# A change to a kernel

A Trainium2 kernel in raw Bass. Each change is traced through the code before it is run; then its result is given, and at the end why.

## The inputs

From the reference program:

~~~python
D_MODEL = 1024
BATCH = 1
SEQ = 1024
DEPTH = 1
HEAD_DIM = 64
BLK = 128
CONV_CH = D_MODEL // 4
CONV_K = 31
SWA_HEADS = 4
SWA_KV_HEADS = 2
SWA_WINDOW = 128
RET_HEADS = 4
RET_QK = 64
RET_V = 128
NSA_HEADS = 4
NSA_CMP_LEN = 32
NSA_CMP_STRIDE = 16
NSA_CMP_HIDDEN = 256
NSA_SLC_LEN = 64
NSA_TOPN = 8
NSA_WINDOW = 512
NSA_FORCE = 1e4
N_EXPERTS = 64
TOP_K = 6
N_GROUPS = 8
TOPK_GROUPS = 4
D_EXPERT = D_MODEL // 4
ROUTE_SCALE = 2.5
MOE_BLK = 128
N_BRANCH = 4
ALPHA = (2 * DEPTH) ** 0.25
BETA = (8 * DEPTH) ** -0.25
LN_EPS = 1e-5
NEG_INF = -1e30
IN_WIDTHS = (
    2 * CONV_CH,
    SWA_HEADS * HEAD_DIM, SWA_KV_HEADS * HEAD_DIM, SWA_KV_HEADS * HEAD_DIM,
    RET_HEADS * RET_QK, RET_HEADS * RET_QK, RET_HEADS * RET_V, RET_HEADS * RET_V,
    NSA_HEADS * HEAD_DIM,
    HEAD_DIM, HEAD_DIM, HEAD_DIM, HEAD_DIM, HEAD_DIM, HEAD_DIM,
    3 * NSA_HEADS,
    N_BRANCH * D_MODEL,
)
kernel_name = 'hybrid_conv_swa_retention_nsa_moe_deepnorm'
~~~

The reference program's inputs, by name, type and shape:

~~~text
x: float32 [1, 1024, 1024]
w_in: float32 [1, 1024, 7308]
conv_dw: float32 [1, 31, 256]
conv_db: float32 [1, 256]
conv_ln_g: float32 [1, 256]
conv_ln_b: float32 [1, 256]
swa_sink: float32 [1, 4]
ret_gn_g: float32 [1, 512]
ret_gn_b: float32 [1, 512]
nsa_pe_k: float32 [1, 32, 64]
nsa_w1_k: float32 [1, 2048, 256]
nsa_w2_k: float32 [1, 256, 64]
nsa_pe_v: float32 [1, 32, 64]
nsa_w1_v: float32 [1, 2048, 256]
nsa_w2_v: float32 [1, 256, 64]
p_conv: float32 [1, 256, 1024]
p_swa: float32 [1, 256, 1024]
p_ret: float32 [1, 512, 1024]
p_nsa: float32 [1, 256, 1024]
w_out: float32 [1, 1024, 1024]
ln1_g: float32 [1, 1024]
ln1_b: float32 [1, 1024]
router_w: float32 [1, 64, 1024]
router_b: float32 [1, 64]
moe_wg: float32 [1, 64, 1024, 256]
moe_wu: float32 [1, 64, 1024, 256]
moe_wd: float32 [1, 64, 256, 1024]
sh_wg: float32 [1, 1024, 256]
sh_wu: float32 [1, 1024, 256]
sh_wd: float32 [1, 256, 1024]
ln2_g: float32 [1, 1024]
ln2_b: float32 [1, 1024]
~~~

## The kernel

This version passes the check below. Parts that the changes do not touch are left out, as marked.

~~~python
from contextlib import ExitStack
# ... lines 2 to 8 stand in the diff
S = 1024
KD = D // P
NT = S // P
HALF = 512
CONV_K, CONV_C = 31, 2
DH = 64
NCMP, CMP_LEN, CMP_STRIDE, CMP_HID = 63, 32, 16, 256
NSLC, SLC = 16, 64
E, NG, TOPG, TOPK, FE = 64, 8, 4, 6, 256
EG = E // NG
ALPHA = float(2 ** 0.25)
EPS = 1e-5
ROUTE = 2.5
# ... lines 22 to 25 left out
MAXB = 128
IN_NAMES = ['x', 'w_in', 'conv_dw', 'conv_db', 'conv_ln_g', 'conv_ln_b', 'swa_sink', 'ret_gn_g', 'ret_gn_b',
            'nsa_pe_k', 'nsa_w1_k', 'nsa_w2_k', 'nsa_pe_v', 'nsa_w1_v', 'nsa_w2_v', 'p_conv', 'p_swa', 'p_ret',
            'p_nsa', 'w_out', 'ln1_g', 'ln1_b', 'router_w', 'router_b', 'moe_wg', 'moe_wu', 'moe_wd',
# ... lines 30 to 32 left out
def constants():
# ... lines 34 to 49 left out
    t, jj = q[:, :, None] + P * n, np.arange(NSLC)[None, None, :]
# ... lines 51 to 53 left out
    out['imp_set'] = np.where(forced, 1e4, np.where(jj > cur, -1.0, 0.0)).reshape(P, -1)
    lg = np.log1p(-(2.0 ** (-5.0 - np.arange(4))))
    k, qq = np.arange(P)[:, None], np.arange(P)[None, :]
    out['decay'] = np.stack([np.where(qq >= k, 0.125 * np.exp(lg[h] * np.maximum(qq - k, 0)), 0) for h in range(4)],
                            1).reshape(P, -1)
    xi = np.exp(lg[:, None] * (np.arange(P) + 1.0)[None, :])
    out['xi'] = np.stack([np.repeat(xi[2 * p:2 * p + 2], 64, 0) for p in range(2)], 1).reshape(P, -1)
    out['zeta'] = (0.125 * np.exp(lg[:, None] * (P - 1 - np.arange(P))[None, :])).T
    cd = np.exp(lg * P)
    out['chunk_decay'] = np.stack([np.repeat(cd[2 * p:2 * p + 2], 64) for p in range(2)], 1)
    out['mean_conv'] = np.full((P, P), 1.0 / (CONV_C * P))
    return {k: np.ascontiguousarray(v, dtype=np.float32) for k, v in out.items()}
def constants_moe():
    r = np.arange(P)[:, None]
    out = {}
    out['ident'] = np.eye(P)
# ... lines 70 to 80 stand in the diff
def packed(tables):
    at, offs = 0, {}
    for k, v in tables.items():
        offs[k] = (at, v.shape[1])
        at += v.shape[1]
    return np.concatenate(list(tables.values()), 1), offs
def chunk_list():
# ... lines 88 to 95 left out
    gates = [('merge', (j, b), one(O_MG + b * D + j * P)) for j in range(KD) for b in range(4)]
# ... lines 97 to 202 left out
def bcast(ap, axis, n):
    ap = ap.unsqueeze(axis)
    shape = list(ap.shape)
    shape[axis] = n
    return ap.broadcast_to(shape)
class Order:
    def __init__(self, eng, sem):
        self.eng, self.sem, self.n = eng, sem, 0
    def after(self, ins):
        self.n += 1
        ins.then_inc(self.sem, 1)
        self.eng.wait_ge(self.sem, self.n)
def mixers(nc, d, c_ap, c_at, yt, gates, sem):
    with ExitStack() as ctx:
        def sb(name, shape, dt=F32):
            return ctx.enter_context(nc.sbuf_tensor(name, shape, dt))
        cst = sb('a_const', [P, c_ap.shape[1]])
        def const(name):
            at, width = c_at[name]
            return cst[:, at:at + width]
        ident = const('ident')
# ... lines 224 to 247 left out
        bank = [ctx.enter_context(nc.psum_tensor(f'a_bank{i}', [P, HALF], F32)) for i in range(8)]
# ... lines 249 to 259 left out
        RET = [dict(v=view(r, 0, 2, S), g=view(r, 2048, 2, S), q=view(r, 4096, S), k=view(r, 5120, S),
# ... lines 261 to 319 left out
        def _(sp):
            for h in range(2):
                sp.dma_start(x_nat[:, 4 * h:4 * h + 4, :],
                             d['x'][0, h * HALF:(h + 1) * HALF, :].rearrange('(n p) d -> p n d', p=P)).then_inc(x_in[h], 16)
# ... lines 324 to 334 left out
        def _(pool):
# ... lines 336 to 344 left out
            pool.dma_start(sink8[:, :], d['swa_sink'].broadcast_to([P, 4])).then_inc(small_in, 16)
            pool.dma_start(gn_g[:, :, :], d['ret_gn_g'].broadcast_to([P, 512]).rearrange('p (a b) -> p a b', b=P)).then_inc(gn_in, 16)
            pool.dma_start(gn_b[:, :, :], d['ret_gn_b'].broadcast_to([P, 512]).rearrange('p (a b) -> p a b', b=P)).then_inc(gn_in, 16)
# ... lines 348 to 375 left out
        def _(pe):
            def quarter(q):
                c, h, part = q // 4, q // 2 % 2, q % 2
# ... lines 379 to 398 left out
            for item in SCHEDULE:
# ... lines 400 to 429 left out
                elif what == 'ret_a':
                    pair, n = item[1:]
                    i = NT * pair + n
                    s, R, blk = i % 2, RET[pair], slice(n * P, (n + 1) * P)
# ... lines 434 to 445 left out
                    for e in range(2):
                        rows = slice(64 * e, 64 * e + 64)
# ... lines 448 to 450 left out
                elif what == 'ret_b':
# ... lines 452 to 463 left out
                    for e in range(2):
                        rows = slice(64 * e, 64 * e + 64)
# ... lines 466 to 499 left out
                elif what == 'hidden':
                    pe.wait_ge(w1_in, 32)
                    pe.wait_ge(z_ready, 2)
                    for kv in range(2):
                        rows = slice(64 * kv, 64 * kv + 64)
# ... lines 505 to 519 left out
                elif what == 'cmp_score':
# ... lines 521 to 524 left out
                    for h in range(4):
                        rows = slice(64 * (h % 2), 64 * (h % 2) + 64)
# ... lines 527 to 530 left out
                elif what == 'score':
# ... lines 532 to 535 left out
                    if un['kind'] == 'swa':
# ... lines 537 to 539 left out
                        rows, qs, keys = slice(64 * (h // 2), 64 * (h // 2) + 64), swa_q[:, h % 2], swa_k
                    else:
                        if u == len(SWA):
                            pe.wait_ge(cmax_done, NT)
                        rows, qs = slice(64 * (h % 2), 64 * (h % 2) + 64), nsa_q[:, h // 2]
                        keys = k_win if un['kind'] == 'win' else k_slc
                    L = un['nb'] * P
# ... lines 547 to 551 left out
                elif what == 'pv':
# ... lines 553 to 556 left out
                    rows = slice(64 * (h % 2), 64 * (h % 2) + 64)
# ... lines 558 to 573 left out
        def _(act):
            order = Order(act, act_order)
            stored = [0, 0]
            def split(c):
# ... lines 578 to 580 left out
                act.activation(w_hi[:, c % 2, :, :], w_raw[:, c % 2, :, :], ACT.Copy).then_inc(w_hi_ready, 1)
# ... lines 582 to 607 left out
            for item in SCHEDULE:
# ... lines 609 to 632 left out
                elif what == 'ret_a':
# ... lines 634 to 640 left out
                    act.activation(RET[pair]['g'][:, :, n * P:(n + 1) * P],
                                   T[:, 2 * P:4 * P].rearrange('p (e c) -> p e c', e=2), ACT.Copy).then_inc(ret_v_out, 1)
# ... lines 643 to 648 left out
                elif what == 'fill':
# ... lines 650 to 674 left out
                    act.activation(out, src, ACT.Copy).then_inc(fill_out, 1)
# ... lines 676 to 703 left out
                elif what == 'compress':
                    act.wait_ge(cmp_done, 1)
                    act.activation(k_cmp[:, 0:NCMP], bank[3][:, 0:NCMP], ACT.Copy)
                    act.activation(v_cmp[0:NCMP, :], bank[4][0:NCMP, 0:DH], ACT.Copy).then_inc(cmp_out, 1)
# ... lines 708 to 714 left out
        def _(dve):
            order = Order(dve, dve_order)
            def split(c):
                dve.wait_ge(w_hi_ready, c + 1)
                dve.tensor_tensor(w_lo[:, c % 2, :, :], w_raw[:, c % 2, :, :], w_hi[:, c % 2, :, :].bitcast(F32),
                                  ALU.subtract).then_inc(w_lo_ready, 1)
# ... lines 721 to 725 left out
            for item in SCHEDULE:
# ... lines 727 to 731 left out
                elif what == 'xt':
# ... lines 733 to 736 left out
                    dve.tensor_tensor(x_lo[:, k, cols], bank[2 + g % 4][:, :], x_hi[:, k, cols].bitcast(F32),
                                      ALU.subtract).then_inc(x_lo_ready, 1)
                elif what == 'conv_h':
# ... lines 740 to 744 left out
                    for c in range(2):
                        body = conv_h[:, c, CONV_K - 1:]
# ... lines 747 to 773 left out
                elif what == 'conv_out':
                    dve.wait_ge(conv_th, 1)
                    dve.wait_ge(conv_norm, 1)
                    dve.scalar_tensor_tensor(conv_y, conv_gate, 1.0, conv_y, ALU.add, ALU.mult).then_inc(conv_fin, 1)
                elif what == 'ret_a':
# ... lines 779 to 790 left out
                    dve.tensor_tensor(q_xi[:, s, :], R['q'][:, n * P:(n + 1) * P],
                                      const('xi')[:, pair * P:(pair + 1) * P], ALU.mult).then_inc(ret_mid, 1)
                elif what == 'ret_b':
                    pair, n = item[1:]
                    i = NT * pair + n
                    R, O = RET[pair], bank[4 + 3 * (i % 2)]
# ... lines 797 to 800 left out
                    else:
                        for e in range(2):
                            rows = slice(64 * e, 64 * e + 64)
# ... lines 804 to 810 left out
                elif what == 'ret_norm':
                    pair = item[1]
                    R = RET[pair]
# ... lines 814 to 822 left out
                    for e in range(2):
                        for n in range(NT):
                            j, blk = e * NT + n, R['v'][:, e, n * P:(n + 1) * P]
# ... lines 826 to 843 left out
                elif what == 'soft':
# ... lines 845 to 848 left out
                    table = {'swa': const('dist_swa'), 'win': const('dist_win'), 'sel': dist_n[:, 0:L]}[kind]
                    table = table[:, table.shape[1] - L:]
# ... lines 851 to 882 left out
                elif what == 'fill' and item[2] == 'pe':
                    dve.wait_ge(fill_out, item[1] + 1)
                    src = kcvc.rearrange('p (i l) -> p l i', l=CMP_STRIDE)
                    for part in range(2):
                        rows = slice(CMP_STRIDE * part, CMP_STRIDE * (part + 1))
                        dve.tensor_tensor(z_cmp[:, rows, 0:NCMP], src[:, :, part:part + NCMP],
                                          bcast(pe_t[:, rows], 2, NCMP), ALU.add).then_inc(z_ready, 1)
                elif what == 'cmp_score':
# ... lines 891 to 903 left out
                    dve.tensor_tensor(t, t, bcast(c_max[:, :], 2, NCMP), ALU.subtract).then_inc(cmax_done, 1)
# ... lines 905 to 921 left out
                    dve.tensor_tensor(t, t, bcast(gate_n[:, n, 0:4], 2, NCMP), ALU.mult).then_inc(csoft_done, 1)
CMP_FILL = next(item[1] for item in SCHEDULE if item[0] == 'fill' and item[2] == 'cmp')
def merge_and_project(nc, d, yt, gates, x1d, x1_n, x1_t, logits, scratch, sem):
    SPLIT = [(0, 2), (2, 4), (4, 8), (8, 10)]
    with ExitStack() as ctx:
        def sb(name, shape, dt=F32):
            return ctx.enter_context(nc.sbuf_tensor(name, shape, dt))
# ... lines 929 to 936 left out
        ident, eps = sb('b_ident', [P, P]), sb('b_eps', [P, 1])
        bank = [ctx.enter_context(nc.psum_tensor(f'b_bank{i}', [P, HALF], F32)) for i in range(8)]
# ... lines 939 to 947 left out
        def _(sp):
            sp.dma_start(ident[:, :], d['ident']).then_inc(id_in, 16)
            sp.dma_start(r_nat[:, :], d['router_w'][0]).then_inc(id_in, 16)
            for j in range(KD):
# ... lines 952 to 963 left out
                if j == 1:
                    sp.dma_start(w_out[:, :, :], d['w_out'][0].rearrange('(k p) n -> p k n', p=P)).then_inc(wo_in, 16)
                    sp.dma_start(g1[:, :], d['ln1_g'].broadcast_to([P, D])).then_inc(ln_in, 16)
                    sp.dma_start(b1[:, :], d['ln1_b'].broadcast_to([P, D])).then_inc(ln_in, 16)
            for t in range(NT):
# ... lines 969 to 971 left out
                if t >= 2:
                    sp.wait_ge(x1_done, t - 1)
                    sp.dma_start(x1d[(t - 2) * P:(t - 1) * P, :], x1_n[:, t - 2, :]).then_inc(x1_stored, 16)
            for t in (NT - 2, NT - 1):
                sp.wait_ge(x1_done, t + 1)
                sp.dma_start(x1d[t * P:(t + 1) * P, :], x1_n[:, t, :]).then_inc(x1_stored, 16)
            sp.wait_ge(x1_stored, 16 * NT)
        @block.tensor
        def _(pe):
# ... lines 981 to 1004 left out
            pe.wait_ge(half_merged, 2 * KD)
# ... lines 1006 to 1023 left out
        def _(act):
            act.wait_ge(r_tr, 1)
            act.activation(r_t[:, :, :], bank[7][:, :].rearrange('p (k e) -> p k e', e=E), ACT.Copy).then_inc(r_ready, 1)
            act.wait_ge(eps_set, 1)
            def scaled(t):
                act.wait_ge(x_in[t % 2], 16 * (t // 2 + 1))
                act.activation(x_row[:, t % 2, :], x_row[:, t % 2, :], ACT.Copy, scale=ALPHA).then_inc(xa_ready, 1)
# ... lines 1031 to 1046 left out
        def _(dve):
# ... lines 1048 to 1064 left out
            dve.wait_ge(half_merged, 2 * KD)
            dve.wait_ge(ln_in, 32)
            for t in range(NT):
                s, row = t % 2, x1_n[:, t, :]
# ... lines 1069 to 1076 left out
                for h in range(2):
                    ins = dve.bn_stats(stats[:, s, h, :], x1_n[:, t, h * HALF:(h + 1) * HALF])
# ... lines 1079 to 1082 left out
                order.after(dve.tensor_scalar(row, row, mv[:, s, 0:1], sd[:, s:s + 1], ALU.subtract, ALU.mult))
                order.after(dve.tensor_tensor(row, row, g1[:, :], ALU.mult))
                dve.tensor_tensor(row, row, b1[:, :], ALU.add).then_inc(x1_done, 1)
def experts(nc, d, c_ap, c_at, x1d, acc, x1_n, x1_t, scores, scratch, out, sem):
    with ExitStack() as ctx:
        def sb(name, shape, dt=F32):
            return ctx.enter_context(nc.sbuf_tensor(name, shape, dt))
        cst = sb('e_const', [P, c_ap.shape[1]])
        def const(name):
            at, width = c_at[name]
            return cst[:, at:at + width]
        ident = const('ident')
        w_gu, w_d = sb('w_gu', [P, 2, 2, KD, FE]), sb('w_d', [P, 2, 2, D])
        s_gu, s_d = sb('s_gu', [P, KD, 2 * FE]), sb('s_d', [P, 2, D])
# ... lines 1097 to 1103 stand in the diff
        cand, cut = r3(4, E + 2), r3(6, E + 2)
        mask, run = r3(8), r3(9)
        gate_w, cmp8 = r3(10), r4(11)
        gs, keep = sb('gs', [P, NT, NG]), sb('keep', [P, NT, NG])
        top = sb('top', [P, NT, 8])
# ... lines 1109 to 1129 stand in the diff
        s_gu_done, s_silu, s_h, s_ht, s_ht_out, s_down, s_y, s_acc_ready, s_a_order, s_p_order = (
            sem(n) for n in ('s_gu_done', 's_silu', 's_h', 's_ht', 's_ht_out', 's_down', 's_y', 's_acc_ready',
                             's_a_order', 's_p_order'))
# ... lines 1133 to 1141 stand in the diff
        block = ctx.enter_context(nc.Block())
        CREDIT = ((gu_done, 2), (h_ready, 2), (ht_done, 2), (down_done, 2), (y_act, 1), (y_dve, 1), (xt_done, 1),
# ... lines 1144 to 1150 stand in the diff
        def _(sp):
            sp.dma_start(cst[:, :], c_ap).then_inc(in_const, 16)
            sp.dma_start(rb[:, :], d['router_b'].broadcast_to([P, E])).then_inc(rb_in, 16)
# ... lines 1154 to 1178 stand in the diff
                sp.wait_ge(row_done, t + 1)
                sp.dma_start(out[0, t * P:(t + 1) * P, :], rows2[:, t, :]).then_inc(out_stored, 16)
            sp.wait_ge(out_stored, 16 * NT)
        @block.gpsimd
        def _(pool):
# ... lines 1184 to 1190 stand in the diff
                if t >= 2:
                    pool.wait_ge(s_ht, t - 1)
                pool.tensor_tensor(hidden[:, s, :], silu[:, s, :], u_sb[:, s, :], ALU.mult).then_inc(s_h, 1)
                pool.wait_ge(s_y, t + 1)
                pool.tensor_tensor(s_acc[:, s, :], s_acc[:, s, :], s_row[:, s, :], ALU.add).then_inc(s_acc_ready, 1)
                pool.wait_ge(s_acc_ready, t + 1)
# ... lines 1197 to 1226 stand in the diff
            pe.wait_ge(sh_in, 48)
            def shared_up(t):
                s = t % 2
                if t >= 2:
                    pe.wait_ge(s_silu, t - 1)
                for k in range(KD):
                    ins = pe.matmul(bank[s][:, :], x1_t[:, k, t * P:(t + 1) * P], s_gu[:, k, :], start=k == 0, stop=k == KD - 1)
                ins.then_inc(s_gu_done, 1)
            def shared_down(t):
# ... lines 1236 to 1239 left out
                for j in range(2):
                    ins = pe.transpose(bank[4][:, j * P:(j + 1) * P], hidden[:, s, j * P:(j + 1) * P], ident)
# ... lines 1242 to 1251 left out
            for t in range(NT):
# ... lines 1253 to 1255 left out
                if t == 4:
                    pe.wait_ge(mask_done, 1)
                    for n in range(NT):
                        o = bank[6][:, n * E:(n + 1) * E]
                        pe.matmul(o, const('before'), mask[:, n, :], start=True, stop=n == 0)
                        if n:
                            pe.matmul(o, const('ones'), run[:, n - 1, :], start=False, stop=True)
                    pe.matmul(bank[7][:, 0:E], const('ones'), run[:, NT - 1, :], start=True, stop=True).then_inc(pos_done, 1)
                if t == 5:
                    pe.wait_ge(ek_done, 1)
                    for i in range(2):
                        pe.matmul(bank[5][0:1, i * MAXB:(i + 1) * MAXB], ek[:, i:i + 1], ident, start=True, stop=True)
                    pe.matmul(bank[5][0:1, 2 * MAXB:2 * MAXB + 1], ek[:, 2:3], const('ones')[:, 0:1], start=True,
                              stop=True).then_inc(tab_done, 1)
# ... lines 1270 to 1326 stand in the diff
                s = t % 2
                act.wait_ge(s_gu_done, t + 1)
                if t >= 2:
                    act.wait_ge(s_h, t - 1)
                act.activation(silu[:, s, :], bank[s][:, 0:FE], ACT.Silu)
                act.activation(u_sb[:, s, :], bank[s][:, FE:2 * FE], ACT.Copy).then_inc(s_silu, 1)
                act.wait_ge(s_ht, t + 1)
                if t:
                    act.wait_ge(s_down, t)
# ... lines 1336 to 1343 stand in the diff
                act.wait_ge(s_down, t + 1)
                for h in range(2):
# ... lines 1346 to 1373 stand in the diff
                act.activation(sd[:, t % 2:t % 2 + 1], mv[:, t % 2, 1:2], ACT.Sqrt, bias=eps[:, 0:1]).then_inc(sd_done2, 1)
        @block.vector
        def _(dve):
            order = Order(dve, d_order)
            X = order.after
            dve.memset(eps[:, :], EPS).then_inc(eps_set2, 1)
            dve.wait_ge(in_const, 16)
            dve.wait_ge(rb_in, 16)
            X(dve.tensor_tensor(biased, scores[:, :, :], bcast(rb[:, :], 1, NT), ALU.add))
# ... lines 1383 to 1386 left out
            X(dve.tensor_tensor(gs[:, :, :], t8[:, :, :, 0], t8[:, :, :, 1], ALU.add))
            other, own = bcast(gs[:, :, :], 2, NG), bcast(gs[:, :, :], 3, NG)
            X(dve.tensor_tensor(t_gt, other, own, ALU.is_gt))
            X(dve.tensor_tensor(t_ge, other, own, ALU.is_ge))
            X(dve.tensor_tensor(t_ge, t_ge, t_gt, ALU.subtract))
            X(dve.tensor_tensor(t_ge.rearrange('p n g h -> p n (g h)'), t_ge.rearrange('p n g h -> p n (g h)'),
                                bcast(const('lower'), 1, NT), ALU.mult))
            X(dve.tensor_tensor(t_gt, t_gt, t_ge, ALU.add))
# ... lines 1395 to 1402 left out
            X(dve.tensor_scalar(gs[:, :, :], keep[:, :, :], 1e30, -1e30, ALU.mult, ALU.add))
            for n in range(NT):
                ins = dve.tensor_tensor(cand[:, n, 0:E].rearrange('p (g h) -> p g h', g=NG),
                                        cand[:, n, 0:E].rearrange('p (g h) -> p g h', g=NG), bcast(gs[:, n, :], 2, EG),
                                        ALU.add)
            X(ins)
            for n in range(NT):
                ins = dve.max(top[:, n, :], cand[:, n, 0:E])
# ... lines 1411 to 1415 left out
            X(dve.tensor_scalar(mask, cut[:, :, 0:E], -3e38, None, ALU.is_equal))
            X(dve.tensor_copy(run[:, 0, :], mask[:, 0, :]))
            for n in range(1, NT):
                ins = dve.tensor_tensor(run[:, n, :], run[:, n - 1, :], mask[:, n, :], ALU.add)
                if n < NT - 1:
                    X(ins)
            ins.then_inc(mask_done, 1)
            X(dve.tensor_tensor(gate_w, scores[:, :, :], mask, ALU.mult))
# ... lines 1424 to 1431 stand in the diff
            X(dve.tensor_tensor(pos[:, :, :], pos[:, :, :], mask, ALU.mult))
            dve.tensor_scalar(pos[:, :, :], pos[:, :, :], -4096.0, None, ALU.add)
            c8 = cmp8.rearrange('p n g h -> p (n g) h')
            X(dve.tensor_copy(le[:, :], bank[7][:, 0:E]))
            X(dve.tensor_tensor(c8, bcast(le[:, :], 2, 8), bcast(const('steps'), 1, E), ALU.is_gt))
            X(dve.reduce_sum(n_blk[:, :], c8, AX.X))
            X(dve.memset(end_blk[:, :], 1.0))
            X(dve.tensor_tensor_scan(le[:, :], end_blk[:, :], n_blk[:, :], 0.0, ALU.mult, ALU.add))
            X(dve.tensor_scalar(end_blk[:, :], le[:, :], const('row'), None, ALU.is_le))
            X(dve.reduce_sum(ek[:, 0:1], end_blk[:, :], AX.X))
            X(dve.tensor_tensor(end_blk[:, :], end_blk[:, :], n_blk[:, :], ALU.mult))
            X(dve.reduce_sum(ek[:, 1:2], end_blk[:, :], AX.X))
            X(dve.tensor_scalar(ek[:, 3:4], ek[:, 0:1], float(E), 8.0, ALU.is_ge, ALU.mult))
            X(dve.tensor_tensor(ek[:, 1:2], const('row'), ek[:, 1:2], ALU.subtract))
            X(dve.tensor_scalar(ek[:, 1:2], ek[:, 1:2], ek[:, 3:4], 8.0, ALU.max, ALU.min))
            X(dve.tensor_scalar(ek[:, 1:2], ek[:, 1:2], float(P), None, ALU.mult))
            X(dve.tensor_scalar(ek[:, 2:3], ek[:, 3:4], 8.0, const('even'), ALU.is_lt, ALU.mult))
            dve.tensor_scalar(ek[:, 0:1], ek[:, 0:1], float(E - 1), None, ALU.min).then_inc(ek_done, 1)
# ... lines 1450 to 1503 stand in the diff
                dve.wait_ge(acc_row_in[t], 16)
                for h in range(2):
                    ins = dve.bn_stats(stats[:, s, h, :], rows2[:, t, h * HALF:(h + 1) * HALF])
                X(ins)
# ... lines 1508 to 1510 left out
                X(dve.tensor_scalar(row, row, mv[:, s, 0:1], sd[:, s:s + 1], ALU.subtract, ALU.mult))
                X(dve.tensor_tensor(row, row, g2, ALU.mult))
                dve.tensor_tensor(row, row, b2, ALU.add).then_inc(row_done, 1)
def program(nc, d, consts, c_at, consts_moe, e_at, out):
    yt = nc.dram_tensor('yt', (10, P, S), F32, kind='Internal').ap()
    gates = nc.dram_tensor('gates', (KD, 4, P, S), F32, kind='Internal').ap()
    x1d = nc.dram_tensor('x1d', (S + P, D), F32, kind='Internal').ap()
    acc = nc.dram_tensor('acc', (S + P, D), F32, kind='Internal').ap()
    with ExitStack() as ctx:
        def sem(name):
            return ctx.enter_context(nc.semaphore(name))
        d = dict(d, ident=consts_moe[:, e_at['ident'][0]:e_at['ident'][0] + P])
# ... lines 1523 to 1527 left out
        merge_and_project(nc, d, yt, gates, x1d, x1_n, x1_t, scores, x1, sem)
        experts(nc, d, consts_moe, e_at, x1d, acc, x1_n, x1_t, scores, x1, out, sem)
# ... lines 1530 to 1541 left out
~~~

## The check

Each version is built for the chip and then run in the instruction-level simulator with its race detector on. The run must end, and the outputs must be finite and agree with the reference within bounds. A version can fail by a data race, a semaphore race, a deadlock, NaN or inf, wrong values, a read of memory that it has not written, or a refusal by the build. The simulator fills memory that was never written with NaN and refuses most reads of bytes that still belong to an earlier tile. The race detector takes semaphore waits and drains, with what follows from them, as order. Queue order serves between TensorE's matmuls and transposes, except in the row-tile case below; on another engine it does not order a compute instruction's write after an earlier compute instruction's read, whatever the distance. It also counts as data races, when nothing orders them, two engines on one PSUM bank and 32-partition quadrant, reads included; two matmuls from different row tiles of one tiling mode into one bank and quadrant; and two Pool instructions in which different Q7 cores both read or both write the same 16 partitions, the cores being counted from each operand's start partition. A wait on an engine's compute instruction covers its earlier compute instructions. Most reads of SBUF or PSUM bytes last written under another tensor's name are refused, padding included.

## Change 1, to the kernel above

~~~diff
--- before.py
+++ after.py
@@ -2,7 +2,7 @@
 import numpy as np
 import concourse.bass as bass
 from concourse import mybir
-F32, F32R, I32 = mybir.dt.float32, mybir.dt.float32r, mybir.dt.int32
+F32, F32R, I32, BF16 = mybir.dt.float32, mybir.dt.float32r, mybir.dt.int32, mybir.dt.bfloat16
 ALU, ACT, AX = mybir.AluOpType, mybir.ActivationFunctionType, mybir.AxisListType
 P = 128
 D = 1024
@@ -70,11 +70,11 @@
     out['before'] = (r < np.arange(P)[None, :])
     out['ones'] = np.ones((P, P))
     out['rank'] = np.tile(np.arange((NT + 1) * P)[None, :], (P, 1))
-    out['tok'] = r + P * np.arange(NT)[None, :] - 1024.0
+    out['tile_tok'] = np.tile(P * np.arange(NT)[None, :] - 1024.0, (P, 1))
     out['row'] = r
     out['neg_row'] = -1.0 * r
     out['row_dummy'] = r + 1024.0
-    out['even'] = (r % 2 == 0)
+    out['even'] = (r % 2 == 0) & (r > 0)
     out['steps'] = np.tile(P * np.arange(8)[None, :], (P, 1))
     out['lower'] = np.tile((np.arange(8)[None, :] < np.arange(8)[:, None]).reshape(1, -1), (P, 1))
     return {k: np.ascontiguousarray(v, dtype=np.float32) for k, v in out.items()}
@@ -1097,7 +1097,8 @@
         area = sb('area', [P, 8192])
         w4 = lambda i: area[:, 2048 * i:2048 * (i + 1)].rearrange('p (s c) -> p s c', s=2)
         x_g, y_out = w4(0), w4(2)
-        x_gt, one_hot = (area[:, 2048 * i:2048 * (i + 1)].rearrange('p (s k c) -> p s k c', s=2, c=P) for i in (1, 3))
+        x_gt = area[:, 2048:4096].rearrange('p (s k c) -> p s k c', s=2, c=P)
+        one_hot = sb('one_hot', [P, 2, NT, P], BF16)
         r3 = lambda i, w=E: area[:, 512 * i:512 * i + NT * w].rearrange('p (n e) -> p n e', n=NT)
         r4 = lambda i: area[:, 512 * i:512 * (i + 1)].rearrange('p (n g h) -> p n g h', n=NT, g=NG)
         biased, t8, t_gt, t_ge = r3(0), r4(1), r4(2), r4(3)
@@ -1109,21 +1110,21 @@
         g_sum = sb('g_sum', [P, NT])
         rb = sb('rb', [P, E])
         pos = sb('pos', [P, NT, E])
-        info = sb('info', [P, NT, E, 3])
+        info = sb('info', [P, NT, E, 6], BF16)
         n_blk, end_blk, le = sb('n_blk', [P, E]), sb('end_blk', [P, E]), sb('le', [P, E])
         ek = sb('ek', [P, 4])
         table = sb('table', [1, 2 * MAXB + 1], I32)
         hidden, silu, u_sb, hid_t = sb('hidden', [P, 2, FE]), sb('silu', [P, 2, FE]), sb('u_sb', [P, 2, FE]), sb('hid_t', [P, 2, P])
-        found, idx_f = sb('found', [P, 2, 3]), sb('idx_f', [P, 1])
-        idx, idx_out = sb('idx', [P, 2], I32), sb('idx_out', [P, 2], I32)
+        found, idx_f = sb('found', [P, 2, 6]), sb('idx_f', [P, 1])
+        row_gate = sb('row_gate', [P, 4])
+        idx_kept, idx, idx_out = sb('idx_kept', [P, 2], I32), sb('idx', [P, 2], I32), sb('idx_out', [P, 2], I32)
         s_row, s_acc = area[:, 6144:8192].rearrange('p (s d) -> p s d', s=2), scratch[:, 2 * NT * D:2 * NT * D + 2 * D].rearrange('p (s d) -> p s d', s=2)
         zero = s_row[:, 0, :]
         g2, b2 = s_gu[:, 0:2, :].rearrange('p a b -> p (a b)'), s_gu[:, 2:4, :].rearrange('p a b -> p (a b)')
         stats, mv, sd, eps = sb('ln2_stats', [P, 2, 2, 6]), sb('ln2_mv', [P, 2, 2]), sb('ln2_sd', [P, 2]), sb('e_eps', [P, 1])
         rows2 = x1_t[:, :, :]
         bank = [ctx.enter_context(nc.psum_tensor(f'e_bank{i}', [P, HALF], F32)) for i in range(8)]
-        in_const, sh_in, rb_in, zero_set, zero_stored = (sem('e_const_in'), sem('sh_in'), sem('rb_in'), sem('zero_set'),
-                                                         sem('zero_stored'))
+        in_const, sh_in, rb_in, zero_set = sem('e_const_in'), sem('sh_in'), sem('rb_in'), sem('zero_set')
         d_order, mask_done, pos_done, ek_done, tab_done, tab_ready, route_ready = (
             sem('d_order'), sem('mask_done'), sem('pos_done'), sem('ek_done'), sem('tab_done'), sem('tab_ready'),
             sem('route_ready'))
@@ -1133,9 +1134,9 @@
         acc_in = [sem('acc_in0'), sem('acc_in1')]
         w_gu_in, w_d_in, gathered = ([sem(f'{n}{i}') for i in range(2)] for n in ('w_gu_in', 'w_d_in', 'gathered'))
         oh_ready, idx_done, idx_ready, xt_done, xgt_ready, gu_done, sg_ready, h_ready, ht_done, ht_ready, down_done, \
-            y_act, y_dve, scattered, added, gathers, so_ready = (
+            y_act, y_dve, scattered, gathers, so_ready = (
                 sem(n) for n in ('oh_ready', 'idx_done', 'idx_ready', 'xt_done', 'xgt_ready', 'gu_done', 'sg_ready',
-                                 'h_ready', 'ht_done', 'ht_ready', 'down_done', 'y_act', 'y_dve', 'scattered', 'added', 'gathers', 'so_ready'))
+                                 'h_ready', 'ht_done', 'ht_ready', 'down_done', 'y_act', 'y_dve', 'scattered', 'gathers', 'so_ready'))
         acc_row_in = [sem(f'acc_row_in{i}') for i in range(NT)]
         ln_in2, eps_set2, mv_done2, sd_done2, row_done, out_stored, f_order = (
             sem(n) for n in ('ln_in2', 'eps_set2', 'mv_done2', 'sd_done2', 'row_done', 'out_stored', 'f_order'))
@@ -1144,7 +1145,7 @@
                   (ht_ready, 1))
         def trips(eng):
             eng.wait_ge(tab_ready, 1)
-            return eng.value_load(table[0:1, 2 * MAXB:2 * MAXB + 1], min_val=1, max_val=MAXB // 2 - 1)
+            return eng.value_load(table[0:1, 2 * MAXB:2 * MAXB + 1], min_val=1, max_val=MAXB // 2 - 4)
         def expert_of(eng, b):
             return eng.value_load(table[0:1, bass.ds(b, 1)], min_val=0, max_val=E - 1)
         @block.sync
@@ -1154,25 +1155,31 @@
             for i, name in enumerate(('sh_wg', 'sh_wu')):
                 sp.dma_start(s_gu[:, :, i * FE:(i + 1) * FE], d[name][0].rearrange('(k p) f -> p k f', p=P)).then_inc(sh_in, 16)
             sp.dma_start(s_d[:, :, :], d['sh_wd'][0].rearrange('(k p) n -> p k n', p=P)).then_inc(sh_in, 16)
-            sp.wait_ge(zero_set, 1)
-            sp.dma_start(x1d[S:S + P, :], zero).then_inc(zero_stored, 16)
             n = trips(sp)
+            def load_up(blk, s):
+                e = expert_of(sp, blk)
+                sp.wait_ge(gu_done, blk + 1)
+                for m, name in enumerate(('moe_wg', 'moe_wu')):
+                    sp.dma_start(w_gu[:, s, m, :, :].rearrange('p k f -> p (k f)'),
+                                 d[name][0, bass.ds(e, 1)].rearrange('a (p k) f -> p (a k f)', k=KD)
+                                 ).then_inc(w_gu_in[s], 16)
+            def load_down(blk, s):
+                e = expert_of(sp, blk)
+                sp.wait_ge(down_done, blk + 1)
+                sp.dma_start(w_d[:, s, :, :].rearrange('p k f -> p (k f)'),
+                             d['moe_wd'][0, bass.ds(e, 1)].rearrange('a (p k) f -> p (a k f)', k=2)
+                             ).then_inc(w_d_in[s], 16)
+            load_up(0, 0)
             with sp.Fori(0, n) as i:
                 for s in range(2):
-                    b = 2 * i + s
-                    e = expert_of(sp, b)
-                    sp.wait_ge(gu_done, b + 1)
-                    for m, name in enumerate(('moe_wg', 'moe_wu')):
-                        sp.dma_start(w_gu[:, s, m, :, :].rearrange('p k f -> p (k f)'),
-                                     d[name][0, bass.ds(e, 1)].rearrange('a (p k) f -> p (a k f)', k=KD)
-                                     ).then_inc(w_gu_in[s], 16)
-                    sp.wait_ge(down_done, b + 1)
-                    sp.dma_start(w_d[:, s, :, :].rearrange('p k f -> p (k f)'),
-                                 d['moe_wd'][0, bass.ds(e, 1)].rearrange('a (p k) f -> p (a k f)', k=2)
-                                 ).then_inc(w_d_in[s], 16)
+                    load_up(2 * i + s + 1, 1 - s)
+                    load_down(2 * i + s, s)
+            load_up(2 * n + 1, 1)
+            for s in range(2):
+                load_down(2 * n + s, s)
             sp.dma_start(g2, d['ln2_g'].broadcast_to([P, D])).then_inc(ln_in2, 16)
             sp.dma_start(b2, d['ln2_b'].broadcast_to([P, D])).then_inc(ln_in2, 16)
-            sp.wait_ge(scattered, 32 * n + 16)
+            sp.wait_ge(scattered, 32 * n + 64)
             for t in range(NT):
                 sp.dma_start(rows2[:, t, :], acc[t * P:(t + 1) * P, :]).then_inc(acc_row_in[t], 16)
             for t in range(NT):
@@ -1184,7 +1191,7 @@
             pool.memset(zero, 0.0).then_inc(zero_set, 1)
             pool.wait_ge(zero_set, 1)
             pool.dma_start(acc[S:S + P, :], zero).then_inc(scattered, 16)
-            pool.sem_inc(added, 1)
+            pool.dma_start(x1d[S:S + P, :], zero).then_inc(scattered, 16)
             for t in range(NT):
                 s = t % 2
                 pool.wait_ge(s_silu, t + 1)
@@ -1197,30 +1204,38 @@
                 pool.dma_start(acc[t * P:(t + 1) * P, :], s_acc[:, s, :]).then_inc(acc_in[s], 16)
             for s in range(2):
                 pool.wait_ge(acc_in[s], 16 * NT // 2)
-            pool.wait_ge(zero_stored, 16)
+            pool.wait_ge(scattered, 32)
             n = trips(pool)
-            def gather(s, blk, before):
+            def gather(s, blk):
                 pool.wait_ge(idx_ready, blk + 1)
-                if before is not None:
-                    pool.wait_ge(xt_done, before)
+                if not isinstance(blk, int) or blk >= 2:
+                    pool.wait_ge(xt_done, blk)
                 pool.sem_inc(gathers, 1)
                 pool.indirect_dma_start(out=x_g[:, s, :], out_offset=None, in_=x1d[:, :],
                                         in_offset=bass.IndirectOffsetOnAxis(ap=idx[:, s:s + 1], axis=0)
                                         ).then_inc(gathered[s], 16)
-            gather(0, 0, None)
+            def body(b, s, ahead=True):
+                if ahead:
+                    gather(1 - s, b + 3)
+                pool.wait_ge(y_act, b + 2)
+                pool.wait_ge(y_dve, b + 2)
+                pool.wait_ge(so_ready, b + 1)
+                pool.wait_ge(scattered, 16 * b + 32)
+                pool.sem_inc(gathers, 1)
+                pool.indirect_dma_start(out=acc[:, :], out_offset=bass.IndirectOffsetOnAxis(ap=idx_out[:, s:s + 1], axis=0),
+                                        in_=y_out[:, s, :], in_offset=None, compute_op=ALU.add
+                                        ).then_inc(scattered, 16)
+            gather(0, 0)
+            gather(1, 1)
+            gather(0, 2)
             with pool.Fori(0, n) as i:
                 for s in range(2):
-                    b = 2 * i + s
-                    gather(1 - s, b + 1, b + 1)
-                    pool.wait_ge(y_act, b + 2)
-                    pool.wait_ge(y_dve, b + 2)
-                    pool.wait_ge(so_ready, b + 1)
-                    pool.wait_ge(scattered, 16 * b + 16)
-                    pool.sem_inc(added, 1)
-                    pool.indirect_dma_start(out=acc[:, :], out_offset=bass.IndirectOffsetOnAxis(ap=idx_out[:, s:s + 1], axis=0),
-                                            in_=y_out[:, s, :], in_offset=None, compute_op=ALU.add
-                                            ).then_inc(scattered, 16)
-            pool.wait_ge(scattered, 32 * n + 16)
+                    body(2 * i + s, s)
+            for s in range(2):
+                body(2 * n + s, s, ahead=False)
+            pool.wait_ge(gathered[0], 16 * n + 32)
+            pool.wait_ge(gathered[1], 16 * n + 16)
+            pool.wait_ge(scattered, 32 * n + 64)
         @block.tensor
         def _(pe):
             pe.wait_ge(in_const, 16)
@@ -1270,57 +1285,66 @@
             n = trips(pe)
             pe.wait_ge(route_ready, 1)
             pe.wait_ge(s_y, NT)
-            def turn(s, count, free):
+            def find(blk, s):
+                e = expert_of(pe, blk)
+                pe.wait_ge(oh_ready, blk + 1)
+                if not isinstance(blk, int) or blk >= 1:
+                    pe.wait_ge(idx_ready, blk)
+                for t in range(NT):
+                    ins = pe.matmul(bank[7][:, 8 * s:8 * s + 6], one_hot[:, s, t, :],
+                                    info[:, t, bass.ds(e, 1), :].rearrange('p a b -> p (a b)'), start=t == 0, stop=t == NT - 1)
+                ins.then_inc(idx_done, 1)
+            def turn(blk, s, count):
                 pe.wait_ge(gathered[s], count)
-                if free is not None:
-                    pe.wait_ge(xgt_ready, free)
+                if not isinstance(blk, int) or blk >= 1:
+                    pe.wait_ge(xgt_ready, blk)
                 for k in range(KD):
                     ins = pe.transpose(bank[4 + k // 4][:, (k % 4) * P:(k % 4 + 1) * P],
                                        x_g[:, s, :].rearrange('p (c k) -> p k c', k=KD)[:, k, :], ident)
                 ins.then_inc(xt_done, 1)
+            def up(blk, s, count):
+                pe.wait_ge(w_gu_in[s], count)
+                pe.wait_ge(xgt_ready, blk + 1)
+                pe.wait_ge(h_ready, blk + 1)
+                for k in range(KD):
+                    ins = pe.matmul(bank[s][:, :].rearrange('p (m f) -> p m f', m=2), x_gt[:, s, k, :],
+                                    w_gu[:, s, :, k, :], start=k == 0, stop=k == KD - 1)
+                ins.then_inc(gu_done, 1)
+            def body(b, s, i, ahead1=True, ahead=True):
+                pe.wait_ge(h_ready, b + 3)
+                pe.wait_ge(ht_ready, b + 1)
+                for j in range(2):
+                    ins = pe.transpose(bank[6][:, j * P:(j + 1) * P],
+                                       hidden[:, s, :].rearrange('p (c k) -> p k c', k=2)[:, j, :], ident)
+                ins.then_inc(ht_done, 1)
+                if ahead:
+                    find(b + 3, 1 - s)
+                if ahead1:
+                    up(b + 1, 1 - s, 32 * i + 32 * (s + 1))
+                if ahead:
+                    turn(b + 2, s, 16 * i + 32)
+                pe.wait_ge(w_d_in[s], 16 * i + 16)
+                pe.wait_ge(ht_ready, b + 2)
+                pe.wait_ge(y_act, b + 1)
+                pe.wait_ge(y_dve, b + 1)
+                for h in range(2):
+                    for j in range(2):
+                        ins = pe.matmul(bank[2 + h][:, :], hid_t[:, j, :], w_d[:, s, j, h * HALF:(h + 1) * HALF],
+                                        start=j == 0, stop=j == 1)
+                ins.then_inc(down_done, 1)
             for sm, v in CREDIT:
                 pe.sem_inc(sm, v)
-            e0 = expert_of(pe, 0)
-            pe.wait_ge(oh_ready, 1)
-            for t in range(NT):
-                ins = pe.matmul(bank[7][:, 0:3], one_hot[:, 0, t, :],
-                                info[:, t, bass.ds(e0, 1), :].rearrange('p a b -> p (a b)'), start=t == 0, stop=t == NT - 1)
-            ins.then_inc(idx_done, 1)
-            turn(0, 16, None)
+            find(0, 0)
+            find(1, 1)
+            find(2, 0)
+            turn(0, 0, 16)
+            up(0, 0, 32)
+            turn(1, 1, 16)
             with pe.Fori(0, n) as i:
                 for s in range(2):
-                    b = 2 * i + s
-                    e = expert_of(pe, b + 1)
-                    pe.wait_ge(oh_ready, b + 2)
-                    pe.wait_ge(idx_ready, b + 1)
-                    for t in range(NT):
-                        ins = pe.matmul(bank[7][:, 4 * (1 - s):4 * (1 - s) + 3], one_hot[:, 1 - s, t, :],
-                                        info[:, t, bass.ds(e, 1), :].rearrange('p a b -> p (a b)'), start=t == 0,
-                                        stop=t == NT - 1)
-                    ins.then_inc(idx_done, 1)
-                    pe.wait_ge(w_gu_in[s], 32 * i + 32)
-                    pe.wait_ge(xgt_ready, b + 1)
-                    pe.wait_ge(h_ready, b + 1)
-                    for k in range(KD):
-                        ins = pe.matmul(bank[s][:, :].rearrange('p (m f) -> p m f', m=2), x_gt[:, s, k, :],
-                                        w_gu[:, s, :, k, :], start=k == 0, stop=k == KD - 1)
-                    ins.then_inc(gu_done, 1)
-                    turn(1 - s, 16 * i + 16 * (s + 1), b + 1)
-                    pe.wait_ge(h_ready, b + 3)
-                    pe.wait_ge(ht_ready, b + 1)
-                    for j in range(2):
-                        ins = pe.transpose(bank[6][:, j * P:(j + 1) * P],
-                                           hidden[:, s, :].rearrange('p (c k) -> p k c', k=2)[:, j, :], ident)
-                    ins.then_inc(ht_done, 1)
-                    pe.wait_ge(w_d_in[s], 16 * i + 16)
-                    pe.wait_ge(ht_ready, b + 2)
-                    pe.wait_ge(y_act, b + 1)
-                    pe.wait_ge(y_dve, b + 1)
-                    for h in range(2):
-                        for j in range(2):
-                            ins = pe.matmul(bank[2 + h][:, :], hid_t[:, j, :], w_d[:, s, j, h * HALF:(h + 1) * HALF],
-                                            start=j == 0, stop=j == 1)
-                    ins.then_inc(down_done, 1)
+                    body(2 * i + s, s, i)
+            for s in range(2):
+                body(2 * n + s, s, n, ahead1=s == 0, ahead=False)
         @block.scalar
         def _(act):
             for t in range(NT):
@@ -1336,8 +1360,7 @@
                 act.activation(hid_t[:, :, :], bank[4][:, 0:2 * P].rearrange('p (j c) -> p j c', j=2), ACT.Copy
                                ).then_inc(s_ht_out, 1)
                 if t == 0:
-                    act.wait_ge(zero_stored, 16)
-                    act.wait_ge(scattered, 16)
+                    act.wait_ge(scattered, 32)
                 if t >= 2:
                     act.wait_ge(acc_in[s], 16 * (t // 2))
                 act.activation(s_row[:, s, :], x1_n[:, t, :], ACT.Copy, scale=ALPHA)
@@ -1346,28 +1369,37 @@
                     ins = act.activation(s_acc[:, s, h * HALF:(h + 1) * HALF], bank[2 + h][:, :], ACT.Copy)
                 ins.then_inc(s_y, 1)
             n = trips(act)
-            def turned(s, blk):
+            def turned(blk, s):
                 act.wait_ge(xt_done, blk + 2)
                 act.wait_ge(gu_done, blk + 1)
                 for h in range(2):
                     ins = act.activation(x_gt[:, s, 4 * h:4 * h + 4, :],
                                          bank[4 + h][:, :].rearrange('p (k c) -> p k c', k=4), ACT.Copy)
                 ins.then_inc(xgt_ready, 1)
+            def gated(blk, s):
+                act.wait_ge(gu_done, blk + 3)
+                act.wait_ge(h_ready, blk + 1)
+                act.activation(silu[:, s, :], bank[s][:, 0:FE], ACT.Silu).then_inc(sg_ready, 1)
+            def body(b, s, ahead1=True, ahead=True):
+                act.wait_ge(ht_done, b + 3)
+                act.wait_ge(down_done, b + 2)
+                act.activation(hid_t[:, :, :], bank[6][:, 0:2 * P].rearrange('p (j c) -> p j c', j=2), ACT.Copy
+                               ).then_inc(ht_ready, 1)
+                if ahead1:
+                    gated(b + 1, 1 - s)
+                if ahead:
+                    turned(b + 2, s)
+                act.wait_ge(down_done, b + 3)
+                act.wait_ge(scattered, 16 * b + 16)
+                act.activation(y_out[:, s, 0:HALF], bank[2][:, :], ACT.Copy).then_inc(y_act, 1)
             turned(0, 0)
+            gated(0, 0)
+            turned(1, 1)
             with act.Fori(0, n) as i:
                 for s in range(2):
-                    b = 2 * i + s
-                    act.wait_ge(gu_done, b + 3)
-                    act.wait_ge(h_ready, b + 1)
-                    act.activation(silu[:, s, :], bank[s][:, 0:FE], ACT.Silu).then_inc(sg_ready, 1)
-                    turned(1 - s, b + 1)
-                    act.wait_ge(ht_done, b + 3)
-                    act.wait_ge(down_done, b + 2)
-                    act.activation(hid_t[:, :, :], bank[6][:, 0:2 * P].rearrange('p (j c) -> p j c', j=2), ACT.Copy
-                                   ).then_inc(ht_ready, 1)
-                    act.wait_ge(down_done, b + 3)
-                    act.wait_ge(added, b + 1)
-                    act.activation(y_out[:, s, 0:HALF], bank[2][:, :], ACT.Copy).then_inc(y_act, 1)
+                    body(2 * i + s, s)
+            for s in range(2):
+                body(2 * n + s, s, ahead1=s == 0, ahead=False)
             act.wait_ge(eps_set2, 1)
             for t in range(NT):
                 act.wait_ge(mv_done2, t + 1)
@@ -1424,8 +1456,13 @@
             X(dve.reduce_sum(g_sum[:, :], gate_w, AX.X))
             X(dve.reciprocal(g_sum[:, :], g_sum[:, :]))
             X(dve.tensor_tensor(gate_w, gate_w, bcast(g_sum[:, :], 2, E), ALU.mult))
-            dve.tensor_scalar(info[:, :, :, 1], gate_w, ROUTE, None, ALU.mult)
-            dve.tensor_copy(info[:, :, :, 0], bcast(const('tok'), 2, E))
+            X(dve.tensor_scalar(gate_w, gate_w, ROUTE, None, ALU.mult))
+            for part in (3, 4, 5):
+                X(dve.tensor_copy(info[:, :, :, part], gate_w))
+                if part < 5:
+                    X(dve.tensor_tensor(gate_w, gate_w, info[:, :, :, part], ALU.subtract))
+            dve.tensor_copy(info[:, :, :, 0], bcast(const('tile_tok'), 2, E))
+            dve.tensor_copy(info[:, :, :, 1], bcast(const('row').broadcast_to([P, NT]), 2, E))
             dve.memset(info[:, :, :, 2], 1.0)
             dve.wait_ge(pos_done, 1)
             X(dve.tensor_scalar(pos[:, :, :], bank[6][:, :].rearrange('p (n e) -> p n e', n=NT), 4096.0, None, ALU.add))
@@ -1450,54 +1487,65 @@
             dve.wait_ge(tab_done, 1)
             dve.tensor_copy(table[:, :], bank[5][0:1, 0:2 * MAXB + 1]).then_inc(tab_ready, 1)
             n = trips(dve)
-            X(dve.memset(found[:, :, :], 0.0))
             dve.nop().then_inc(route_ready, 1)
-            def one_hots(s, blk):
+            def one_hots(blk, s):
                 e = expert_of(dve, blk)
                 first = dve.value_load(table[0:1, bass.ds(blk + MAXB, 1)], min_val=0, max_val=NT * P)
                 ranks = const('rank')[:, bass.ds(first, P)]
+                if not isinstance(blk, int) or blk >= 2:
+                    dve.wait_ge(idx_done, blk - 1)
                 dve.tensor_tensor(one_hot[:, s, :, :], bcast(ranks, 1, NT),
                                   pos[:, :, bass.ds(e, 1)].broadcast_to([P, NT, P]), ALU.is_equal).then_inc(oh_ready, 1)
-            def rows(s, blk):
+            def keep_rows(s):
+                dve.tensor_copy(row_gate[:, 2 + s:3 + s], row_gate[:, s:s + 1])
+                return dve.tensor_copy(idx_kept[:, s:s + 1], idx[:, s:s + 1])
+            def rows(blk, s):
                 dve.wait_ge(idx_done, blk + 1)
-                X2(dve.tensor_copy(found[:, s, :], bank[7][:, 4 * s:4 * s + 3]))
-                X2(dve.scalar_tensor_tensor(idx_f[:, :], found[:, s, 2:3], const('neg_row'), found[:, s, 0:1], ALU.mult,
-                                            ALU.add))
-                dve.tensor_scalar(idx[:, s:s + 1], idx_f[:, :], const('row_dummy'), None, ALU.add).then_inc(idx_ready, 1)
-            f_count = [0]
-            def X2(ins):
+                if not isinstance(blk, int) or blk >= 2:
+                    dve.wait_ge(xt_done, blk)
+                    keep_rows(s)
+                wait_f(dve.tensor_copy(found[:, s, :], bank[7][:, 8 * s:8 * s + 6]), blk, 1)
+                wait_f(dve.scalar_tensor_tensor(idx_f[:, :], found[:, s, 2:3], const('neg_row'), found[:, s, 0:1],
+                                                ALU.mult, ALU.add), blk, 2)
+                dve.reduce_sum(row_gate[:, s:s + 1], found[:, s, 3:6], AX.X)
+                dve.tensor_scalar(idx[:, s:s + 1], idx_f[:, :], found[:, s, 1:2], const('row_dummy'), ALU.add, ALU.add
+                                  ).then_inc(idx_ready, 1)
+            def wait_f(ins, blk, k):
                 ins.then_inc(f_order, 1)
-                f_count[0] += 1
-                dve.wait_ge(f_order, f_count[0])
-            dve.wait_ge(s_acc_ready, NT)
+                dve.wait_ge(f_order, 2 * blk + k)
+            def hide(blk, s):
+                dve.wait_ge(sg_ready, blk + 1)
+                dve.wait_ge(ht_done, blk + 1)
+                dve.wait_ge(idx_ready, blk + 3)
+                dve.scalar_tensor_tensor(hidden[:, s, :], bank[s][:, FE:2 * FE], row_gate[:, 2 + s:3 + s], silu[:, s, :],
+                                         ALU.mult, ALU.mult).then_inc(h_ready, 1)
+                dve.wait_ge(scattered, 16 * blk + 16)
+                dve.tensor_copy(idx_out[:, s:s + 1], idx_kept[:, s:s + 1]).then_inc(so_ready, 1)
+            def body(b, s, ahead1=True, ahead=True):
+                if ahead:
+                    rows(b + 3, 1 - s)
+                elif ahead1:
+                    keep_rows(1 - s).then_inc(idx_ready, 1)
+                if ahead1:
+                    hide(b + 1, 1 - s)
+                if ahead:
+                    one_hots(b + 4, s)
+                dve.wait_ge(down_done, b + 3)
+                dve.wait_ge(scattered, 16 * b + 16)
+                dve.tensor_copy(y_out[:, s, HALF:D], bank[3][:, :]).then_inc(y_dve, 1)
             one_hots(0, 0)
             one_hots(1, 1)
             rows(0, 0)
-            base = f_count[0]
+            rows(1, 1)
+            one_hots(2, 0)
+            rows(2, 0)
+            hide(0, 0)
+            one_hots(3, 1)
             with dve.Fori(0, n) as i:
-                f = [0]
-                def X2(ins):
-                    ins.then_inc(f_order, 1)
-                    f[0] += 1
-                    dve.wait_ge(f_order, i * 4 + (base + f[0]))
                 for s in range(2):
-                    b = 2 * i + s
-                    r = 1 - s
-                    dve.wait_ge(idx_done, b + 2)
-                    X2(dve.tensor_copy(found[:, r, :], bank[7][:, 4 * r:4 * r + 3]))
-                    X2(dve.scalar_tensor_tensor(idx_f[:, :], found[:, r, 2:3], const('neg_row'), found[:, r, 0:1],
-                                                ALU.mult, ALU.add))
-                    dve.tensor_scalar(idx[:, r:r + 1], idx_f[:, :], const('row_dummy'), None, ALU.add).then_inc(idx_ready, 1)
-                    dve.wait_ge(added, b + 1)
-                    dve.wait_ge(idx_ready, b + 1)
-                    dve.tensor_copy(idx_out[:, s:s + 1], idx[:, s:s + 1]).then_inc(so_ready, 1)
-                    one_hots(s, b + 2)
-                    dve.wait_ge(sg_ready, b + 1)
-                    dve.wait_ge(ht_done, b + 1)
-                    dve.scalar_tensor_tensor(hidden[:, s, :], bank[s][:, FE:2 * FE], found[:, s, 1:2], silu[:, s, :],
-                                             ALU.mult, ALU.mult).then_inc(h_ready, 1)
-                    dve.wait_ge(down_done, b + 3)
-                    dve.tensor_copy(y_out[:, s, HALF:D], bank[3][:, :]).then_inc(y_dve, 1)
+                    body(2 * i + s, s)
+            for s in range(2):
+                body(2 * n + s, s, ahead1=s == 0, ahead=False)
             dve.wait_ge(ln_in2, 32)
             for t in range(NT):
                 s, row = t % 2, rows2[:, t, :]
~~~

### Trace

1. Hunks in diff order.
- `BF16` is added. Table `tok` becomes `tile_tok` (same width), and `even` loses row 0.
- `one_hot` leaves `area` for its own bf16 tensor; `info` is bf16 with 6 fields; `found` has 6 columns; `row_gate` and `idx_kept` are new.
- `zero_stored` and `added` go; the `trips` maximum becomes 60.
- SP: `load_up` runs a block ahead, with a tail after the loop.
- Pool: the x1d zero store moves here, gathers run three ahead, and two blocks are peeled.
- PE, ACT and DVE are pipelined through `body`; `memset(found)` and `dve.wait_ge(s_acc_ready, NT)` go.

2. Trip count. Old n was the number of even used rows, ceil(nb/2); without row 0 it is one less. Loop plus tail run 2n+2 blocks, the old number. 1024·6 routes give nb from 48 to at most 111, so n is 23 to 55, inside [1, 60]. The furthest table lookup is `one_hots(b+4)`: even for i = 60, s = 1 the column is 128+125 = 253, below 257. `rank` is 1152 wide and `first` at most 1024, so 128 columns fit.

3. Numerics. `tile_tok` is a multiple of 128 from -1024 to -128, `row` is 0..127, and the flag is 1: all exact in bf16. The gate is split into three bf16 parts, with `X` after each copy and subtract, so about 24 bits survive. A hit gives -row + tile_tok + tok_row + row + 1024, the token; a miss gives 1024+row, a unique dummy row. Two pointer scalars, both fp32, are legal. The matmul has bf16 on both sides and fp32 PSUM out.

4. Does losing `X(dve.memset(found...))` leave `route_ready` on a bare nop? `trips(dve)` waits `tab_ready` 1, raised by the table `tensor_copy`; that wait covers the earlier writes of `info` and `pos`. All six `found` columns are written by the PSUM copy, and all six `info` fields are filled.

5. What did `s_acc_ready` protect? `one_hot` overlapped `s_row` in area 6144..8191, which Pool reads. The new `one_hot` has its own bytes. The first write to `hidden` follows PE's `s_y` wait through `sg_ready`. Nothing else needs it.

6. Zero stores. Both add 16 to `scattered`; ACT (before overwriting `s_row`) and Pool wait 32. Can a later wait of 16 (`hide(0)`, y of b=0) be met by either DMA? DVE reaches it after `sg_ready`, hence after gather 0, hence after Pool's wait of 32; ACT waited 32 itself. Both increments are already ordered.

7. `scattered` in the loop. Scatter b waits 16b+32, so one is in flight at a time. `y_out` and `idx_out` wait 16b+16 for their block b: scatters 0..b-2 done, exactly the last user of the slot. The end is 32+16(2n+2) = 32n+64, as SP and Pool wait.

8. Gathers. Block b+3 in slot 1-s waits `xt_done` b+3; with one credit, turns 0..b+1 are done, freeing `x_g`. `turn(b+2, s, 16*i+32)` is gather number i+2 of the slot. The extra block 2n+2 gives slot 0 n+2 gathers (16n+32) and slot 1 n+1 (16n+16): the closing waits agree.

9. Weights. `up(b+1)` waits 32i+32 for s=0 (load i+1 of slot 1) and 32i+64 for s=1 (load i+2 of slot 0). The tail waits 32n+32, supplied by `load_up(2n+1, 1)`. `load_up` waits gu_done blk+1: with credit 2, ups 0..blk-2 are done. `load_down` is alike.

10. DVE write-after-read. `rows(blk)` rewrites `idx`, `found`, `row_gate` of a slot. `xt_done` blk means turn(blk-2), hence gather(blk-2), hence `idx_ready` blk-1, so rows(blk-2) has finished. `keep_rows` reads idx before the rewrite; `wait_f` between them covers that read. `idx_f` is single: find(blk) waits `idx_ready` blk, so its former reader is done. Kept columns were last read by hide(blk-4) relative to rows(blk); the preceding `rows` waited `f_order`, covering both those reads. `f_order` is 2 per block, so 2*blk+1 and +2 are right for blk 0, 1, 2 and b+3.

11. Kept values. hide(blk) waits `idx_ready` blk+3, which rows(blk+2) raises after keeping. The tail has 2n+3 from rows plus one from `keep_rows(1)` = 2n+4 = (2n+1)+3.

12. PSUM. Bank 7: find waits `idx_ready` blk, after DVE's copy out. Banks 4 and 5: `xgt_ready` blk. Banks 0 and 1: `h_ready` blk+1, with DVE reading after `sg_ready`. Bank 6: `ht_ready`. Banks 2 and 3: `y_act`, `y_dve`. No pair of engines is left loose.

13. Deadlock. Prologue: find 0, 1, 2 need oh 1..3 and idx up to 2, which DVE issues before rows(2); rows(2) waits xt 2, and turn(0) follows find(2) using gather 0. up(0), gated(0), turn(1), then hide(0). Middle trip: PE find(b+3) needs rows(b+2) and one_hots(b+3), both from body b-1; rows(b+3) needs that find; gated(b+1) needs up(b+1), whose turned(b+1) was in ACT body b-1; hide(b+1) needs scatter b-1, whose inputs are from body b-1 or earlier. Tail: hide(2n+1) makes h_ready 2n+4, which PE's last body awaits. No cycle.

14. Space, as far as printed, in bytes: w_gu 32768, w_d 16384, s_gu 16384, s_d 8192, constants 6480, area 32768, one_hot 4096, gs/keep/top 768, g_sum/rb/pos/info 8480, n_blk..le 768, ek/table 1044, hidden..hid_t 7168, small ones 216: 135516. `scratch` reaches at least 73728 and `scores` 2048 if they are as indexed: 211292. The Trainium skill's SBUF size page gives about 208 KiB usable, 212992. It fits narrowly, but the allocation of `scratch` and `scores` is left out.

15. Forecast: the counts agree at first, middle and last trips. The riskiest new access is DVE's overwrite of `idx` while a gather may read it, closed by `dve.wait_ge(xt_done, blk)`. What remains is the narrow space and the unprinted allocations. A pass is expected.

Verdict before the run: it passes the check (chance of passing: 82 in 100).

### Result

The version passed the check.

## Why change 1 passed

A near version failed with a data race:

~~~text
PsumBankConflict: PSUM bank conflict (core 0): PE WRITE(e_bank7) and the earlier DVE READ(e_bank7) both use PSUM bank 7, partitions 0-31, and nothing orders them: the earlier instruction is DVE instruction #1492 and engine PE is only synchronized with DVE instructions through #1491.
Prior Instruction I-11745 : DVE TensorCopy wait:S[idx_done]>=1 out=[dt.float32@found_set:[[12, 128], [1, 6]]] in=[dt.float32@e_bank7_set:[[512, 128], [1, 6]]]  update:S[f_order]++1
[cut]
~~~

From that version to this one (the hunks that bear on the fault; 13 others are left out):

~~~diff
--- before.py
+++ after.py
@@ -1281,6 +1289,6 @@
                 e = expert_of(pe, blk)
                 pe.wait_ge(oh_ready, blk + 1)
-                if blk is not 0 and blk is not 1:
-                    pe.wait_ge(idx_ready, blk - 1)
+                if not isinstance(blk, int) or blk >= 1:
+                    pe.wait_ge(idx_ready, blk)
                 for t in range(NT):
                     ins = pe.matmul(bank[7][:, 8 * s:8 * s + 6], one_hot[:, s, t, :],
~~~

The easiest place to break is PSUM bank 7. `find(blk, s)` writes `bank[7][:, 8 * s:8 * s + 6]`, so both slots share one bank, and `rows(blk, s)` has DVE copy it out into `found`. Separate columns do not help: by the skill's PSUM page, and by the check, TensorE and VectorE may not touch one bank and 32-partition quadrant at once.

The line that keeps it right is `pe.wait_ge(idx_ready, blk)`, taken for every blk from 1. Each `rows` adds one to `idx_ready` in its last instruction, so blk means that rows 0 to blk-1 have copied their columns out.

The near version had `if blk is not 0 and blk is not 1:` and `pe.wait_ge(idx_ready, blk - 1)`. `find(1, 1)` took no such wait, and in later ones the `idx_ready` wait alone did not cover `rows(blk-1)`; in the DVE order printed here their wait for `oh_ready` blk+1 covers it, since `one_hots(blk)` follows `rows(blk-1)`.

Its message gives a DVE read with `wait:S[idx_done]>=1`, a copy of six columns that updates `f_order`, which is `rows(0, 0)`. PE was synchronized only through #1491, one instruction earlier. The PE write is not identified in what is shown of the message; it is likely `find(1, 1)`, which waits only for `oh_ready` 2, raised before that copy.

The new wait also suits the moved calls: `rows(1, 1)` precedes `rows(2, 0)` on DVE, so `find(2, 0)` gets its 2.

On a chip. No chip run of this version is shown, and a pass in the simulator leaves that open.

The trace in hindsight. Step 12 decided it, with "find waits `idx_ready` blk, after DVE's copy out", and step 13 showed that the stronger wait closes no cycle. Step 14 rested on the left-out allocations of `scratch` and `scores`; the build's acceptance settles that space doubt. The run also settles the step 13 ordering for this input; other trip counts were not run.

To carry over. When a pipelined lookup puts two slots in different columns of one PSUM bank, check that the matmul for block blk waits for the read-out of blk-1, not just of its own slot's last block, and check the literal prologue calls as well as the loop.
